# A change to a kernel

A Trainium2 kernel in raw Bass. Each change is traced through the code before it is run; then its result is given, and at the end why.

## The inputs

From the reference program:

~~~python
D_MODEL = 1024
BATCH = 1
SEQ = 128
DEPTH = 1
DEC_BATCH = 1
DEC_SEQ = 512
PAST_LEN = 128
GRID_W = 64
D_SSM = D_MODEL // 2
SSM_CH = 16
N_SSM_GROUPS = D_SSM // SSM_CH
SSM_STATE = 64
D_CONV = D_MODEL // 2
CONV_HEADS = 8
CONV_WIDTH = 3
D_MIX = D_SSM + D_CONV
D_IN = D_SSM + 3 * D_CONV
N_MOD = 6
PEER_HEADS = 8
PEER_NKEYS = 128
PEER_TOPK = 16
PEER_DQ = D_MODEL // 4
N_EXPERTS = PEER_NKEYS ** 2
TOKEN_BLOCK = 128
EPS = 1e-6
kernel_name = "hybrid_s5_shortconv_peer_diffusion_step"
~~~

The reference program's inputs, by name, type and shape:

~~~text
x_prompt: float32 [1, 128, 1024]
x_sample: float32 [1, 512, 1024]
state_ssm_re: float32 [1, 1, 2, 32, 64]
state_ssm_im: float32 [1, 1, 2, 32, 64]
c: float32 [1, 1024]
c_ctx: float32 [1024]
w_mod: float32 [1, 1024, 6144]
b_mod: float32 [1, 6144]
norm1_g: float32 [1, 1024]
norm2_g: float32 [1, 1024]
w_in: float32 [1, 1024, 2048]
lam_re: float32 [1, 2, 32, 64]
lam_im: float32 [1, 2, 32, 64]
log_dt: float32 [1, 2, 32]
b_re: float32 [1, 2, 32, 64, 16]
b_im: float32 [1, 2, 32, 64, 16]
c_re: float32 [1, 2, 32, 16, 64]
c_im: float32 [1, 2, 32, 16, 64]
d_skip: float32 [1, 512]
w_glu: float32 [1, 512, 512]
b_glu: float32 [1, 512]
conv_w: float32 [1, 3, 512]
conv_b: float32 [1, 512]
out_norm_g: float32 [1, 1024]
w_out: float32 [1, 1024, 1024]
w_query: float32 [1, 1024, 2048]
sub_keys: float32 [1, 2, 128, 128]
expert_u: float32 [1, 16384, 1024]
expert_v: float32 [1, 16384, 1024]
final_norm_g: float32 [1024]
~~~

## The kernel

This version passes the check below. Parts that the changes do not touch are left out, as marked.

~~~python
from contextlib import ExitStack
import concourse.bass as bass
from concourse import mybir
F32 = mybir.dt.float32
U32 = mybir.dt.uint32
I32 = mybir.dt.int32
ALU = mybir.AluOpType
ACT = mybir.ActivationFunctionType
AX = mybir.AxisListType
P = 128
D = 1024
KD = D // P
CTX = 128
LAT = 512
T = CTX + LAT
NBLK = T // P
ROW_W = 64
DS = D // 2
DC = D // 2
KS = DS // P
# ... lines 21 to 25 left out
NCC = CTX // Q
NCL = LAT // Q
NCH = NCC + NCL
NQ = 2 * NPAIR
NLAG = 2 * Q - 1
NMOD = 6
NMT = NMOD * KD
MCH = 2
HEADS = 8
TOPK = 16
# ... lines 36 to 41 stand in the diff
PI_IN = 3.1415925
C1 = 6.28125
C2 = 0.0019350051879882812
C3 = TWO_PI - C1 - C2
COL_BMOD = 0
COL_N1 = COL_BMOD + NMT
COL_N2 = COL_N1 + KD
COL_NF = COL_N2 + KD
# ... lines 50 to 54 left out
class Chain:
    def __init__(self, eng, sem, base=0):
        self.eng, self.sem, self.n, self.base = eng, sem, 0, base
    def __call__(self, *instructions, hold=False):
        for ins in instructions:
            self.n += 1
            ins.then_inc(self.sem, 1)
        self.eng.wait_ge(self.sem, self.n + self.base)
        if hold:
            self.eng.nop(nofuse=True)
def build(nc, xT, condT, cols, w_mod, w_u, w_tiles, w_o, ssm, bc, dskip, skT, w_query, table, y_out, st_out, kfull):
    ctx = ExitStack()
    with ctx:
        def sb(name, shape, dt=F32):
            return ctx.enter_context(nc.sbuf_tensor(name, shape, dt))
        def sem(name):
            return ctx.enter_context(nc.semaphore(name))
        bank = [ctx.enter_context(nc.psum_tensor(f"bank{i}", [P, 512], F32)) for i in range(8)]
        hT_r = sb("hT_r", [P, KD * T])
        x_r = sb("x_r", [P, KD * T])
        mix_r = sb("mix_r", [P, KD * T])
        r1 = sb("r1", [P, 17408])
        r2 = sb("r2", [P, 17408])
        hT = hT_r[:, :].rearrange("p (k t) -> p k t", k=KD)
# ... lines 79 to 86 left out
        cc_t = mix_r[:, 0:T]
        pr_t = mix_r[:, T:2 * T]
        cv_t = mix_r[:, 2 * T:3 * T]
        BPT = r1[:, 0:8192].rearrange("p (q r n) -> p q r n", q=NQ, r=2)
        CP = r1[:, 8192:17408].rearrange("p (r q j c) -> p r q j c", r=2, q=NQ, j=Q + 1)
        M = r1[:, 0:4096].rearrange("p (g x) -> p g x", g=NG)
        Hb = r1[:, 4096:4096 + NCH * 2 * NPAIR].rearrange("p (c r q) -> p c r q", c=NCH, r=2)
        wm = r2[:, 0:4096].rearrange("p (a k m) -> p a k m", a=2, k=KD)
        gT = r2[:, 0:KS * T].rearrange("p (k t) -> p k t", k=KS)
# ... lines 96 to 106 left out
        wo = r1[:, 0:8192].rearrange("p (m k c) -> p m k c", m=KD, k=KD)
        rs = r2[:, 15360:15360 + T]
        rs2 = r1[:, 16384:16384 + T]
        sq = [r2[:, 16000:16000 + T], r2[:, 16640:16640 + T]]
        sq2 = [r1[:, 8192:8192 + T], r1[:, 8192 + T:8192 + 2 * T]]
        rows = r1[:, 0:SLOTS * 2 * D].rearrange("p (s x) -> p s x", s=SLOTS)
        wq = r2[:, 0:KD * 2048].rearrange("p (k m) -> p k m", k=KD)
# ... lines 114 to 140 stand in the diff
        cond = sb("cond", [P, KD, 2])
        modT = sb("modT", [P, NMT, 2])
        modrow = sb("modrow", [64, MCH * P])
        gs = sb("gs", [P, KD, 2])
        ssmv = sb("ssmv", [P, 5, NQ])
        sv = sb("sv", [P, 12, NQ])
        kint = sb("kint", [P, NQ], I32)
        AR = sb("AR", [P, 2, NQ])
        AI = sb("AI", [P, 2, NQ])
        fin = sb("fin", [P, 2, NQ])
        scan_a = sb("scan_a", [P, 2, NQ])
        scan_b = sb("scan_b", [P, 2, NQ])
        sk = sb("sk", [P, 2, NKEY])
        eps_c = sb("eps_c", [P, 1])
        frs = sb("frs", [P, P])
        small = sb("small", [P, 4])
        i16 = sb("i16", [P, 2, TOPK], U32)
        pos = sb("pos", [P, TOPK], U32)
        ab = sb("ab", [P, TOPK, 2], U32)
        gidx = sb("gidx", [P, 2, TOPK], U32)
# ... lines 161 to 174 left out
        row_in = [sem(f"row_in{i}") for i in range(SLOTS)]
# ... lines 176 to 196 left out
        xs_ready = sem("xs_ready")
        h_ready = sem("h_ready")
# ... lines 199 to 216 left out
        y_ev = sem("y_ev")
        y_gelu = sem("y_gelu")
        gt_mm = sem("gt_mm")
        gt_ev = sem("gt_ev")
        glu_sig = sem("glu_sig")
        glu_ev = sem("glu_ev")
        mix_ready = sem("mix_ready")
# ... lines 224 to 242 stand in the diff
        x2_ready = sem("x2_ready")
        fsq_ready = sem("fsq_ready")
        fs_mm = sem("fs_mm")
        frt = sem("frt")
        out_ready = sem("out_ready")
        out_dma = sem("out_dma")
        fin_seq = sem("fin_seq")
# ... lines 250 to 253 left out
        assert NM2 % KS == 0 and NM_BODY == 4
        MOD_AT = [None, 0, 2]
        NCONV = 3 * KS
        CP_POOL = 20
        SQ_CONV, SQ_SSM, SQ_2 = KD, KD + KS, KD + 2 * KS
        RT_CONV, RT_SSM, RT_2 = 1, 1 + KS, 2 + KS
        XS_CONV, XS_SSM, XS_2 = KD, KD + KS, KD + KS + 1
# ... lines 261 to 268 stand in the diff
            CW = MCH * P
            sp.dma_start(cond[:, :, :], condT).then_inc(ld_cond, 16)
            sp.dma_start(colv[:, :], cols).then_inc(ld_cond, 16)
            sp.dma_start(ssmv[:, :, :], ssm).then_inc(ld_ssm, 16)
            sp.dma_start(bcs, bc).then_inc(ld_ssm, 16)
            for n in range(2):
                sp.dma_start(wm[:, n, :, :], w_mod_v[:, :, n * CW:(n + 1) * CW]).then_inc(wm_in[n], 16)
            sp.dma_start(hT, xT).then_inc(ld_x, 16)
# ... lines 277 to 306 left out
            for k in range(2, 6):
                sp.dma_start(wq[:, k, :], w_query[:, k, :]).then_inc(ld_wq, 16)
            sp.wait_ge(z_mm, NCONV + KS)
            sp.wait_ge(mix_ready, KS)
            for k in (6, 7):
                sp.dma_start(wq[:, k, :], w_query[:, k, :]).then_inc(ld_wq, 16)
            sp.wait_ge(glu_ev, KS)
            for k in (0, 1):
                sp.dma_start(wq[:, k, :], w_query[:, k, :]).then_inc(ld_wq, 16)
            for b in range(NBLK):
                sp.wait_ge(out_ready, b + 1)
                sp.dma_start(y_out[:, :, b * P:(b + 1) * P], peer.rearrange("p (k t) -> p k t", k=KD)).then_inc(out_dma, 16)
            sp.wait_ge(out_dma, 16 * NBLK)
# ... lines 320 to 322 left out
        def _(pe):
            mm = nc.tensor.matmul
# ... lines 325 to 347 left out
            def add_squares(first, k, count, w, s, b0, b1):
                pe.wait_ge(sq_ready, first + k + 1)
                mm(bank[b0][:, :], w[:, :], s[(first + k) % 2][:, CTX:T], start=(k == 0), stop=(k == count - 1))
                mm(bank[b1][:, 0:CTX], w[:, :], s[(first + k) % 2][:, 0:CTX], start=(k == 0), stop=(k == count - 1)).then_inc(sq_used, 1)
# ... lines 352 to 369 left out
            for s in range(0, Q, 2):
                if s >= 4:
                    pe.wait_ge(u_ev, s - 2)
                for k in range(KD):
                    if s == 0:
                        pe.wait_ge(h_ready, k + 1)
# ... lines 376 to 443 left out
            for g4 in range(NG // 4):
# ... lines 445 to 447 left out
                for j in range(4):
# ... lines 449 to 453 left out
                    for r in range(2):
                        mm(out, HH[rows_a, :, r, 0, pr], CP[rows_a, r, pr, 1:Q + 1, :].rearrange("p j c -> p (j c)"),
                           start=False, stop=False)
                        last = mm(out, Hb[rows_a, :, r, pr], CP[rows_a, r, NPAIR + pr, 0:Q, :].rearrange("p j c -> p (j c)"),
# ... lines 458 to 465 left out
            for n in range(2 * KS):
# ... lines 467 to 470 left out
                for j in range(4):
                    last = nc.tensor.transpose(bank[2 + n % 2][:, j * NCH:(j + 1) * NCH],
                                               Y[:, 4 * th + j, cb_ * P:(cb_ + 1) * P], ident[0:NCH, 0:NCH])
# ... lines 474 to 480 left out
            for m in range(KS):
                add_squares(SQ_SSM, m, KS, ones, sq2, 4, 5)
            def out_part(m, first, ks):
                for k in ks:
                    mm(bank[m % 2][:, :], wo[:, m, k, :], mix[:, k, CTX:T], start=first and k == ks[0], stop=not first and k == ks[-1])
                for k in ks:
                    last = mm(bank[2 + m % 2][:, 0:CTX], wo[:, m, k, :], mix[:, k, 0:CTX],
# ... lines 488 to 496 left out
            for m in range(KD):
                if m >= 2:
                    pe.wait_ge(x1_ready, 2 * (m - 1))
                    out_part(m, True, conv_half)
                out_part(m, False, ssm_half).then_inc(z_mm, 1)
                if m >= 1:
                    add_squares(SQ_2, m - 1, KD, ones, sq2, 4, 5)
            add_squares(SQ_2, KD - 1, KD, ones, sq2, 4, 5)
            def query(t):
# ... lines 506 to 553 stand in the diff
            pe.wait_ge(ld_wq, 16 * KD)
# ... lines 555 to 587 stand in the diff
        def _(act):
            A = nc.scalar.activation
            link = Chain(act, act_seq)
            act.wait_ge(ld_cond, 32)
            A(cond[:, :, :], cond[:, :, :], ACT.Silu).then_inc(silu_done, 1)
            act.wait_ge(ld_ssm, 32)
            A(sv[:, 0, :], ssmv[:, 2, :], ACT.Exp).then_inc(ssm_act, 1)
            act.wait_ge(ssm_dve, 1)
            A(sv[:, 3, :], sv[:, 1, :], ACT.Exp).then_inc(ssm_act, 1)
            act.wait_ge(ssm_dve, 2)
            A(sv[:, 6, :], sv[:, 4, :], ACT.Sin).then_inc(ssm_act, 1)
            A(sv[:, 7, :], sv[:, 5, :], ACT.Sin).then_inc(ssm_act, 1)
# ... lines 600 to 603 left out
            def mod_rows(chunk, a):
                act.wait_ge(mod_mm, chunk + 1)
                row = slice(32 * a, 32 * a + 2)
                A(modrow[row, :], bank[6 + a][row, 0:MCH * P], ACT.Copy).then_inc(mod_row, 1)
            def mod_take(chunk, a):
                act.wait_ge(mod_tr, chunk + 1)
                for m in range(MCH):
                    at = chunk * MCH + m
                    last = A(modT[:, bass.ds(at, 1), :].rearrange("p a c -> p (a c)"), bank[6 + a][:, MCH * P + 2 * m:MCH * P + 2 * m + 2],
                             ACT.Identity, bias=colv[:, bass.ds(at + COL_BMOD, 1)])
# ... lines 614 to 619 left out
            def take_input(g):
                act.wait_ge(bpt_mm, g + 1)
                A(BPT[:, 2 * g:2 * g + 2, :, :].rearrange("p q r n -> p (q r n)"), bank[4 + g % 2][:, :], ACT.Copy).then_inc(bpt_ev, 1)
            def square(src, place, s):
                if place >= 2:
                    act.wait_ge(sq_used, place - 1)
                A(s[place % 2], src, ACT.Square).then_inc(sq_ready, 1)
            def roots(used, o, b0, b1, width, xs):
                act.wait_ge(sq_used, used)
                if xs:
                    act.wait_ge(xs_ready, xs)
                A(o[:, 0:CTX], bank[b1][:, 0:CTX], ACT.Sqrt, scale=1.0 / width, bias=eps_c[:, 0:1]).then_inc(rms_act, 1)
                A(o[:, CTX:T], bank[b0][:, :], ACT.Sqrt, scale=1.0 / width, bias=eps_c[:, 0:1]).then_inc(rms_act, 1)
            def modulate(shift, k, c, lo, hi):
                return A(hT[:, k, lo:hi], hT[:, k, lo:hi], ACT.Identity, scale=gs[:, k, c:c + 1],
                         bias=modT[:, shift * KD + k, c:c + 1])
# ... lines 636 to 644 left out
            for k in range(KD):
                act.wait_ge(xs_ready, k + 1)
                modulate(0, k, 0, 0, CTX)
                modulate(0, k, 1, CTX, T).then_inc(h_ready, 1)
            def take_u(s):
                act.wait_ge(u_mm, s + 1)
                A(uc[:, :, s, :], bank[(s + 2) % 4][0:NCH, :].rearrange("p (g c) -> p g c", g=NG), ACT.Copy).then_inc(u_ev, 1)
# ... lines 652 to 660 left out
            for g4 in range(NG // 4):
                act.wait_ge(ut_mm, g4 + 1)
                A(U[:, 4 * g4:4 * g4 + 4, :].rearrange("p g c -> p (g c)"), bank[2 + g4 % 2][:, 0:4 * NCH], ACT.Copy).then_inc(ut_ev, 1)
# ... lines 664 to 682 left out
            with nc.scalar.Fori(0, KS) as i:
                act.wait_ge(z_mm, i * 3 + 1)
                act.wait_ge(ch_ev, i + 1)
                A(cc_t[:, CTX:T], bank[0][:, :], ACT.Copy)
                A(cc_t[:, 0:CTX], bank[3][:, 0:CTX], ACT.Copy).then_inc(cc_ev, 1)
# ... lines 688 to 694 left out
            A(Hb[:, 0:NCC, :, :], HH[:, NCC - 1::-1, :, 1, :], ACT.Copy).then_inc(hb_ready, 1)
            A(Hb[:, NCC:NCH, :, :], HH[:, NCH - 1:NCC - 1:-1, :, 1, :], ACT.Copy).then_inc(hb_ready, 1)
# ... lines 697 to 700 left out
            for m in range(KS):
                act.wait_ge(y_ev, 2 * m + 2)
                ym = Y[:, :, m * P:(m + 1) * P]
                A(ym, ym, ACT.Gelu_apprx_tanh).then_inc(y_gelu, 1)
            for n in range(2 * KS):
                act.wait_ge(gt_mm, n + 1)
                cb_, th = n // 2, n % 2
                A(gT[:, cb_, :].rearrange("p (c t) -> p t c", t=Q)[:, 4 * th:4 * th + 4, :],
                  bank[2 + n % 2][:, 0:4 * NCH].rearrange("p (t c) -> p t c", t=4), ACT.Copy).then_inc(gt_ev, 1)
            for m in range(KS):
                act.wait_ge(z_mm, NCONV + m + 1)
                A(mix[:, m, CTX:T], bank[m % 2][:, :], ACT.Sigmoid, bias=col(COL_BGLU + m)).then_inc(glu_sig, 1)
                A(mix[:, m, 0:CTX], bank[2 + m % 2][:, 0:CTX], ACT.Sigmoid, bias=col(COL_BGLU + m)).then_inc(glu_sig, 1)
# ... lines 714 to 718 left out
            for k in range(KD):
                act.wait_ge(x1_ready, 2 * k + 2)
                square(xt[:, k, :], SQ_2 + k, sq2)
            roots(SQ_2 + KD, rs2, 4, 5, D, XS_SSM + 1)
            act.wait_ge(mod_ready, 2)
            act.wait_ge(xs_ready, XS_2 + 1)
            for k in range(KD):
# ... lines 726 to 755 stand in the diff
                    act.wait_ge(out_dma, b * 16)
                A(peer[:, 0:512], bank[ACC[b % 2][0]][:, :], ACT.Copy)
                A(peer[:, 512:1024], bank[ACC[b % 2][1]][:, :], ACT.Copy).then_inc(peer_ev, 1)
            def final_square(b):
                act.wait_ge(x2_ready, b + 1)
                A(peer.rearrange("p (k t) -> p k t", k=KD), xt[:, :, b * P:(b + 1) * P], ACT.Square).then_inc(fsq_ready, 1)
# ... lines 762 to 791 stand in the diff
        @block.vector
        def _(dve):
            V = nc.vector
            link = Chain(dve, dve_seq)
            tt, ts, stt = V.tensor_tensor, V.tensor_scalar, V.scalar_tensor_tensor
            dve.wait_ge(ld_ssm, 32)
            dve.wait_ge(ssm_act, 1)
            lre, lim, dt = ssmv[:, 0, :], ssmv[:, 1, :], sv[:, 0, :]
            tt(sv[:, 1, :], lre, dt, ALU.mult).then_inc(ssm_dve, 1)
            link(tt(sv[:, 2, :], lim, dt, ALU.mult))
            link(ts(sv[:, 8, :], sv[:, 2, :], 1.0 / TWO_PI, None, ALU.mult))
            link(V.tensor_copy(kint[:, :], sv[:, 8, :]))
            link(V.tensor_copy(sv[:, 8, :], kint[:, :]))
            link(stt(sv[:, 4, :], sv[:, 8, :], -C1, sv[:, 2, :], ALU.mult, ALU.add))
            link(stt(sv[:, 4, :], sv[:, 8, :], -C2, sv[:, 4, :], ALU.mult, ALU.add))
            link(stt(sv[:, 4, :], sv[:, 8, :], -C3, sv[:, 4, :], ALU.mult, ALU.add))
            link(ts(sv[:, 5, :], sv[:, 4, :], TWO_PI / 4, None, ALU.add))
            link(ts(sv[:, 9, :], sv[:, 5, :], TWO_PI / 2, -TWO_PI, ALU.is_gt, ALU.mult))
            link(tt(sv[:, 5, :], sv[:, 5, :], sv[:, 9, :], ALU.add))
            link(ts(sv[:, 5, :], sv[:, 5, :], PI_IN, -PI_IN, ALU.min, ALU.max))
            ts(sv[:, 4, :], sv[:, 4, :], PI_IN, -PI_IN, ALU.min, ALU.max).then_inc(ssm_dve, 1)
            dve.wait_ge(ssm_act, 4)
            def cmul(o, a, b, t):
                link(tt(o[0], a[0], b[0], ALU.mult), tt(t, a[1], b[1], ALU.mult))
                link(tt(o[0], o[0], t, ALU.subtract))
                link(tt(o[1], a[0], b[1], ALU.mult), tt(t, a[1], b[0], ALU.mult))
                link(tt(o[1], o[1], t, ALU.add))
            link(V.memset(P9[:, 0, 0, :], 1.0), V.memset(P9[:, 0, 1, :], 0.0))
            link(tt(P9[:, 1, 0, :], sv[:, 3, :], sv[:, 7, :], ALU.mult),
                 tt(P9[:, 1, 1, :], sv[:, 3, :], sv[:, 6, :], ALU.mult))
            n = 1
            while n < Q:
                o = [P9[:, n + 1:2 * n + 1, r, :] for r in range(2)]
                x = [P9[:, n:n + 1, r, :].broadcast_to([P, n, NQ]) for r in range(2)]
# ... lines 826 to 828 left out
            link(*[V.tensor_copy(P9r[:, j, :, :], P9[:, Q - j, :, :]) for j in range(Q + 1)])
            link(V.tensor_copy(AR[:, 0, :], P9[:, Q, 0, :]), V.tensor_copy(AR[:, 1, :], P9[:, Q, 0, :]),
                 V.tensor_copy(AI[:, 1, :], P9[:, Q, 1, :]), ts(AI[:, 0, :], P9[:, Q, 1, :], -1.0, None, ALU.mult))
            V.tensor_copy(sv[:, 11, :], sv[:, 3, :]).then_inc(p9_ready, 1)
            link(ts(sv[:, 0, :], P9[:, 1, 0, :], -1.0, None, ALU.add))
            link(tt(sv[:, 1, :], lre, lre, ALU.mult), tt(sv[:, 2, :], lim, lim, ALU.mult))
            link(tt(sv[:, 1, :], sv[:, 1, :], sv[:, 2, :], ALU.add))
            link(V.reciprocal(sv[:, 2, :], sv[:, 1, :]))
            im = P9[:, 1, 1, :]
            link(tt(sv[:, 4, :], sv[:, 0, :], lre, ALU.mult), tt(sv[:, 5, :], im, lim, ALU.mult))
            link(tt(sv[:, 4, :], sv[:, 4, :], sv[:, 5, :], ALU.add))
            link(tt(sv[:, 6, :], im, lre, ALU.mult), tt(sv[:, 7, :], sv[:, 0, :], lim, ALU.mult))
            link(tt(sv[:, 6, :], sv[:, 6, :], sv[:, 7, :], ALU.subtract))
# ... lines 842 to 845 left out
            def chunk_inputs(d):
# ... lines 847 to 852 left out
                V.tensor_copy(sv[:, 9, :], sv[:, 4, :]).then_inc(bp_ready, 1)
            def gains(sc_at, g_at, turn):
                dve.wait_ge(mod_free, turn)
                g = colv[:, g_at:g_at + KD].rearrange("p (k a) -> p k a", a=1).broadcast_to([P, KD, 2])
                stt(gs[:, :, :], modT[:, sc_at * KD:(sc_at + 1) * KD, :], 1.0, g, ALU.add, ALU.mult).then_inc(mod_ready, 1)
# ... lines 858 to 863 left out
            for k in range(KD):
                tt(hT[:, k, :], hT[:, k, :], rs, ALU.mult).then_inc(xs_ready, 1)
# ... lines 866 to 879 left out
            V.tensor_copy(sv[:, 10, :], sv[:, 4, :]).then_inc(cp_ready, 1)
            dve.wait_ge(xs_ready, KD)
            link(V.memset(Bd, 0.0))
            V.tensor_copy(Bd[0:64, :, :, 0:GC], Bb[0:64, :, :, :]).then_inc(bb_ready, 1)
            V.tensor_copy(Bd[64:128, :, :, GC:2 * GC], Bb[64:128, :, :, :]).then_inc(bb_ready, 1)
            dve.wait_ge(ld_dsk, 16)
            dve.wait_ge(ut_mm, NG // 4)
            tt(uc, uc, dsk.rearrange("p (g a c) -> p g a c", g=NG, a=1).broadcast_to([NCH, NG, Q, GC]), ALU.mult).then_inc(ud_ready, 1)
# ... lines 888 to 902 left out
            with nc.vector.Fori(0, KS) as i:
# ... lines 904 to 908 left out
                tt(pr_t[:, 0:CTX], cc_t[:, 0:CTX], bank[4][:, 0:CTX], ALU.mult).then_inc(ch_ev, 1)
                dve.wait_ge(ch_ev, i + 2)
                cl(ts(cv_t, pr_t, w[1], colv[:, bass.ds(i + COL_CB, 1)], ALU.mult, ALU.add))
                for lo, hi, rw in ((0, CTX, CTX), (CTX, T, ROW_W)):
                    pv = pr_t[:, lo:hi].rearrange("p (r w) -> p r w", w=rw)
                    cv = cv_t[:, lo:hi].rearrange("p (r w) -> p r w", w=rw)
                    cl(stt(cv[:, :, 1:rw], pv[:, :, 0:rw - 1], w[0], cv[:, :, 1:rw], ALU.mult, ALU.add))
                    cl(stt(cv[:, :, 0:rw - 1], pv[:, :, 1:rw], w[2], cv[:, :, 0:rw - 1], ALU.mult, ALU.add))
                dve.wait_ge(z_mm, i * 3 + 3)
                out = mix[:, bass.ds(i + KS, 1), :].rearrange("p a t -> p (a t)")
                cl(tt(out[:, CTX:T], cv_t[:, CTX:T], bank[2][:, :], ALU.mult))
                while cl.n < STEP:
                    cl(tt(small[:, 2:3], eps_c[:, :], eps_c[:, :], ALU.mult))
                tt(out[:, 0:CTX], cv_t[:, 0:CTX], bank[5][:, 0:CTX], ALU.mult).then_inc(cb_ev, 1)
                dve.wait_ge(cb_ev, i + 2)
            dve.wait_ge(ud_ready, 1)
            for g4 in range(NG // 4):
                dve.wait_ge(y_mm, g4 + 1)
                for j in range(4):
                    g = 2 * (4 * (g4 // 2) + j) + g4 % 2
                    cj = slice(g * GC, (g + 1) * GC)
                    last = tt(Y[:, :, cj], bank[g4 % 2][0:NCH, j * P:(j + 1) * P].rearrange("p (t c) -> p t c", t=Q),
                              uc[:, g, :, :], ALU.add)
                last.then_inc(y_ev, 1)
                if g4 in NORM_AT:
# ... lines 934 to 937 left out
                    V.tensor_copy(small[:, 2:3], eps_c[:, :]).then_inc(xs_ready, 1)
            dve.wait_ge(gt_ev, 2 * KS)
            for m in range(KS):
                dve.wait_ge(glu_sig, 2 * (m + 1))
                tt(mix[:, m, :], mix[:, m, :], gT[:, m, :], ALU.mult).then_inc(glu_ev, 1)
# ... lines 943 to 946 left out
            V.tensor_copy(small[:, 2:3], eps_c[:, :]).then_inc(xs_ready, 1)
            gains(4, COL_N2, NMT // MCH + 2)
            dve.wait_ge(ld_x2, 16)
            for m in range(KD):
                dve.wait_ge(z_mm, NCONV + KS + m + 1)
                g1 = modT[:, 2 * KD + m, :]
                stt(xt[:, m, CTX:T], bank[m % 2][:, :], g1[:, 1:2], xt[:, m, CTX:T], ALU.mult, ALU.add).then_inc(x1_ready, 1)
                stt(xt[:, m, 0:CTX], bank[2 + m % 2][:, 0:CTX], g1[:, 0:1], xt[:, m, 0:CTX], ALU.mult, ALU.add).then_inc(x1_ready, 1)
            dve.wait_ge(x1_ready, 2 * KD)
            unroot(rs2, RT_2, 0)
            tt(hT[:, :, 0:CTX], xt[:, :, 0:CTX], rs2[:, 0:CTX].rearrange("p (a t) -> p a t", a=1).broadcast_to([P, KD, CTX]),
               ALU.mult).then_inc(xs_ready, 1)
# ... lines 959 to 968 stand in the diff
                cl(*[V.max(m16[:, h, 0:8], sc[:, h, :]) for h in range(2)], hold=True)
                cl(*[V.max_index(i16[:, h, 0:8], m16[:, h, 0:8], sc[:, h, :]) for h in range(2)],
                   *[V.match_replace(sc2[:, h, :], m16[:, h, 0:8], sc[:, h, :], NEG) for h in range(2)], hold=True)
            def next_keys(cl, t):
                cl(*[V.max(m16[:, h, 8:16], sc2[:, h, :]) for h in range(2)], hold=True)
                cl(*[V.max_index(i16[:, h, 8:16], m16[:, h, 8:16], sc2[:, h, :]) for h in range(2)])
            def best_sums(cl, t):
                c2 = cand.rearrange("p (a b) -> p a b", a=TOPK)
                cl(tt(c2, m16[:, 0, :].rearrange("p (a b) -> p a b", b=1).broadcast_to([P, TOPK, TOPK]),
                      m16[:, 1, :].rearrange("p (a b) -> p a b", a=1).broadcast_to([P, TOPK, TOPK]), ALU.add), hold=True)
                cl(V.max(top[:, 0:8], cand), hold=True)
                cl(V.max_index(pos[:, 0:8], top[:, 0:8], cand), V.match_replace(cand2, top[:, 0:8], cand, NEG), hold=True)
            def next_sums(cl, t):
                cl(V.max(top[:, 8:16], cand2), ts(small[:, 0:1], top[:, 0:1], -1.0, None, ALU.mult), hold=True)
                V.max_index(pos[:, 8:16], top[:, 8:16], cand2).then_inc(cand_ready, 1)
                dve.wait_ge(cand_ready, t + 1)
            def match_places(cl, t):
                cl(ts(ab[:, :, 0], pos[:, :], 4, None, ALU.logical_shift_right), ts(ab[:, :, 1], pos[:, :], 15, None, ALU.bitwise_and),
                   ts(i12[:, 0, :], i16[:, 0, :], float(NKEY), None, ALU.mult), V.tensor_copy(i12[:, 1, :], i16[:, 1, :]))
                cl(tt(e4, ab[:, :, :].rearrange("p k (h j) -> p k h j", j=1).broadcast_to([P, TOPK, 2, TOPK]),
# ... lines 989 to 1023 stand in the diff
                xb = xt[:, :, b * P:(b + 1) * P]
                dve.wait_ge(frt, b + 1)
                fl(V.reciprocal(frs[:, :], frs[:, :]))
# ... lines 1027 to 1064 stand in the diff
            for q4 in range(0, CP_POOL, 4):
                q = slice(q4, q4 + 4)
                w = P9 if q4 < NPAIR else P9r
                J = Q + 1
                pw = [w[:, :, r, q].rearrange("p s (q a) -> p q s a", a=1).broadcast_to([P, 4, J, GC]) for r in range(2)]
                cv = [bcs[:, 2 + r, q, :].rearrange("p q (a c) -> p q a c", a=1).broadcast_to([P, 4, J, GC]) for r in range(2)]
                o = [CP[:, r, q, :, :] for r in range(2)]
                T_ = G_.tensor_tensor
# ... lines 1073 to 1075 left out
                link(T_(o[1], o[1], tp, ALU.add))
                link(G_.tensor_scalar(o[1], o[1], -1.0, None, ALU.mult))
            G_.memset(scan_a[:, :, :], 0.0).then_inc(cp_ready, 1)
            pool.wait_ge(s_ev, 16)
            pool.wait_ge(cp_ready, 2)
            link(G_.tensor_copy(fin[:, :, :], HHs[:, NCC, :, :]))
            link(G_.tensor_copy(HHs[:, NCC, :, :], ssmv[:, 3:5, :]), G_.memset(HHs[:, 0, :, :], 0.0))
            def step(cl, prev, cur, hold):
                cl(G_.tensor_tensor(scan_a[:, :, :], prev, AR[:, :, :], ALU.mult),
                   G_.tensor_tensor(scan_b[:, 0, :], prev[:, 1, :], AI[:, 0, :], ALU.mult),
                   G_.tensor_tensor(scan_b[:, 1, :], prev[:, 0, :], AI[:, 1, :], ALU.mult), hold=hold)
                cl(G_.tensor_tensor(scan_a[:, :, :], scan_a[:, :, :], cur, ALU.add), hold=hold)
                cl(G_.tensor_tensor(cur, scan_a[:, :, :], scan_b[:, :, :], ALU.add), hold=hold)
            def at(slot):
                return HHs[:, bass.ds(slot, 1), :, :].rearrange("p a r x -> p (a r) x")
            base, STEP_OPS = link.n, 5
            for first, steps in ((0, NCC - 1), (NCC, NCL - 1)):
                with nc.gpsimd.Fori(0, steps // 3) as i:
                    cl = Chain(pool, pool_seq, i * (3 * STEP_OPS) + base)
                    for j in range(3):
                        step(cl, at(i * 3 + (first + j)), at(i * 3 + (first + j + 1)), True)
                base += steps * STEP_OPS
            link.n = base
# ... lines 1099 to 1105 stand in the diff
                    pool.wait_ge(v_done, G * TOPK + (k + 1))
                    pool.nop(nofuse=True)
                    G_.indirect_dma_start(rows[:, k % SLOTS, :], None, table,
                                          bass.IndirectOffsetOnAxis(gidx[:, e, k:k + 1], 0)).then_inc(row_in[k % SLOTS], 16)
    return nc
def _layout(i):
    import numpy as np
    def colt(v):
        return np.asarray(v).reshape(-1, P).T
    a = {k: np.asarray(v) for k, v in i.items()}
    x = np.concatenate([a["x_prompt"][0], a["x_sample"][0]], axis=0)
    out = {"xT": x.reshape(T, KD, P).transpose(2, 1, 0)}
# ... lines 1118 to 1135 left out
    dt = np.broadcast_to(a["log_dt"][0][:, :, None], (2, NG, NS))
# ... lines 1137 to 1139 left out
    out["dskip"] = np.broadcast_to(a["d_skip"][0][None], (NCH, DS))
# ... lines 1141 to 1144 left out
def kernel(**inputs):
# ... lines 1146 to 1151 left out
    args.append(nc.dram_tensor("y_out", (P, KD, T), F32, kind="ExternalOutput").ap())
# ... lines 1153 to 1160 left out
~~~

## The check

Each version is built for the chip and then run in the instruction-level simulator with its race detector on. The run must end, and the outputs must be finite and agree with the reference within bounds. A version can fail by a data race, a semaphore race, a deadlock, NaN or inf, wrong values, a read of memory that it has not written, or a refusal by the build. The simulator fills memory that was never written with NaN and refuses most reads of bytes that still belong to an earlier tile. The race detector takes semaphore waits and drains, with what follows from them, as order. Queue order serves between TensorE's matmuls and transposes, except in the row-tile case below; on another engine it does not order a compute instruction's write after an earlier compute instruction's read, whatever the distance. It also counts as data races, when nothing orders them, two engines on one PSUM bank and 32-partition quadrant, reads included; two matmuls from different row tiles of one tiling mode into one bank and quadrant; and two Pool instructions in which different Q7 cores both read or both write the same 16 partitions, the cores being counted from each operand's start partition. A wait on an engine's compute instruction covers its earlier compute instructions. Most reads of SBUF or PSUM bytes last written under another tensor's name are refused, padding included.

## Change 1, to the kernel above

~~~diff
--- before.py
+++ after.py
@@ -36,6 +36,8 @@
 NKEY = 128
 DQ = 256
 SLOTS = 8
+TG = 32
+NTG = P // TG
 EPS = 1e-6
 NEG = -3.0e38
 TWO_PI = 6.283185307179586
@@ -114,27 +116,25 @@
         peer = r2[:, 16384:17408]
         def mx(a, n):
             return mix_r[:, a:a + n]
-        h2c = [mx(0, 1024), mx(1024, 1024)]
-        q_s = mx(2048, 256)
-        qT = mx(2304, 256).rearrange("p (h t) -> p h t", h=2)
-        sc = mx(2560, 256).rearrange("p (h n) -> p h n", h=2)
-        sc2 = mx(2816, 256).rearrange("p (h n) -> p h n", h=2)
-        cand = mx(3072, 256)
-        cand2 = mx(3328, 256)
-        eq = mx(3584, 512)
-        diag = mx(4096, 512).rearrange("p (a m) -> p a m", a=4)
-        m16 = mx(4608, 32).rearrange("p (h n) -> p h n", h=2)
-        i12 = mx(4640, 32).rearrange("p (h n) -> p h n", h=2)
-        e16 = mx(4672, 16)
-        top = mx(4688, 16)
-        hid = mx(4704, 32).rearrange("p (a n) -> p a n", a=2)
-        gel = mx(4736, 32).rearrange("p (a n) -> p a n", a=2)
-        gate = mx(4768, 32).rearrange("p (a n) -> p a n", a=2)
-        g2b = mx(4800, NBLK * KD).rearrange("p (b k) -> p b k", b=NBLK)
-        idf = mx(4848, TOPK)
+        h2r = [mx(0, 1024), mx(1024, 1024), mx(2048, 1024), r1[:, 16384:17408]]
+        qT = mx(3072, 256).rearrange("p (h t) -> p h t", h=2)
+        sc = mx(3328, 256).rearrange("p (h n) -> p h n", h=2)
+        sc2 = mx(3584, 256).rearrange("p (h n) -> p h n", h=2)
+        cand = mx(3840, 256)
+        cand2 = mx(4096, 256)
+        eq = mx(4352, 512)
+        m16 = mx(4864, 32).rearrange("p (h n) -> p h n", h=2)
+        i12 = mx(4896, 32).rearrange("p (h n) -> p h n", h=2)
+        e16 = mx(4928, 16)
+        top = mx(4944, 16)
+        hid = mx(4960, 32).rearrange("p (a n) -> p a n", a=2)
+        gel = mx(4992, 32).rearrange("p (a n) -> p a n", a=2)
+        gate = mx(5024, 32).rearrange("p (a n) -> p a n", a=2)
+        gi = mx(5056, 32).rearrange("p (a n) -> p a n", a=2)
         ident = sb("ident", [P, P])
         ones = sb("ones", [P, P])
-        zeros = sb("zeros", [P, P])
+        fold = sb("fold", [P, TG])
+        wgt = sb("wgt", [P, 2, NTG, TG])
         headones = sb("headones", [P, P])
         iota = sb("iota", [P, TOPK])
         colv = sb("colv", [P, NCOL])
@@ -224,19 +224,20 @@
         x1_ready = sem("x1_ready")
         q_mm = sem("q_mm")
         q_ev = sem("q_ev")
-        qt_mm = sem("qt_mm")
-        qt_ev = sem("qt_ev")
+        gi_ready = sem("gi_ready")
+        gi_mm = sem("gi_mm")
         sc_mm = sem("sc_mm")
         sc_ev = sem("sc_ev")
         cand_ready = sem("cand_ready")
         exp_done = sem("exp_done")
         topk_done = sem("topk_done")
         topk_seq = sem("topk_seq")
+        act_done = sem("act_done")
         h2c_mm = sem("h2c_mm")
         h2c_ready = sem("h2c_ready")
         dot_done = sem("dot_done")
         gelu_done = sem("gelu_done")
-        diag_ready = sem("diag_ready")
+        wgt_ready = sem("wgt_ready")
         v_done = sem("v_done")
         peer_ev = sem("peer_ev")
         pt_mm = sem("pt_mm")
@@ -261,8 +262,8 @@
         block = ctx.enter_context(nc.Block())
         NORM_AT = [1, 3, 5, 6]
         TOPK_AT = 4
-        EXP_AT = TOPK_AT + 3
         ACC = [(0, 1), (6, 7)]
+        NALL = NBLK * HEADS
         @block.sync
         def _(sp):
             w_mod_v = w_mod.rearrange("(k p) m -> p k m", p=P)
@@ -506,48 +507,55 @@
                 blk, col0 = t // HEADS, (t % HEADS) * DQ
                 if t:
                     pe.wait_ge(sc_ev, t)
-                for k in range(KD):
-                    if t == 0:
-                        pe.wait_ge(h_ready, KD + k + 1)
-                    last = mm(bank[2][:, 0:DQ], hT[:, k, blk * P:(blk + 1) * P], wq[:, k, col0:col0 + DQ],
-                              start=(k == 0), stop=(k == KD - 1))
+                for h in range(2):
+                    for k in range(KD):
+                        if t == 0 and h == 0:
+                            pe.wait_ge(h_ready, KD + k + 1)
+                        last = mm(bank[2][:, h * P:(h + 1) * P], wq[:, k, col0 + h * P:col0 + (h + 1) * P], hT[:, k, blk * P:(blk + 1) * P],
+                                  start=(k == 0), stop=(k == KD - 1))
                 last.then_inc(q_mm, 1)
-            def query_turn(t):
+            def scores(t):
                 pe.wait_ge(q_ev, t + 1)
-                for h in range(2):
-                    last = nc.tensor.transpose(bank[3][:, h * P:(h + 1) * P], q_s[:, h * P:(h + 1) * P], ident[:, :])
-                last.then_inc(qt_mm, 1)
-            def scores(t):
-                pe.wait_ge(qt_ev, t + 1)
                 for h in range(2):
                     last = mm(bank[2][:, DQ + h * P:DQ + (h + 1) * P], qT[:, h, :], sk[:, h, :], start=True, stop=True)
                 last.then_inc(sc_mm, 1)
-            def add_rows(G, k):
-                pe.wait_ge(diag_ready, G * TOPK + k + 1)
+            def spread_experts(t):
+                pe.wait_ge(gi_ready, t + 1)
+                for s in range(4):
+                    for tg in range(NTG):
+                        last = mm(bank[3][TG * s:TG * s + TG, 8 * tg:8 * tg + 8], ident[:, TG * tg:TG * tg + TG], gi[:, :, 4 * s:4 * s + 4],
+                                  start=True, stop=True)
+                last.then_inc(gi_mm, 1)
+            def add_rows(G, g):
+                pe.wait_ge(wgt_ready, 4 * G + g + 1)
                 for h in range(2):
-                    last = mm(bank[ACC[G // HEADS % 2][h]][:, :], diag[:, k % 4, :], rows[:, k % SLOTS, D + h * 512:D + (h + 1) * 512],
-                              start=False, stop=False, skip_group_check=True)
-                last.then_inc(v_done, 1)
+                    for tg in range(NTG):
+                        s = (4 * g + tg) % SLOTS
+                        last = mm(bank[ACC[G // HEADS % 2][h]][TG * tg:TG * tg + TG, :], wgt[:, g % 2, tg, :],
+                                  rows[:, s, D + h * 512:D + (h + 1) * 512],
+                                  start=(G % HEADS == 0 and g == 0), stop=(G % HEADS == HEADS - 1 and g == 3))
+                        if h:
+                            last.then_inc(v_done, 1)
             def turn_hidden(b):
                 if b >= 2:
                     pe.wait_ge(x2_ready, b - 1)
-                for k in range(KD):
-                    last = nc.tensor.transpose(bank[4 + k // 4][:, (k % 4) * P:(k % 4 + 1) * P], hT[:, k, b * P:(b + 1) * P], ident[:, :])
-                last.then_inc(h2c_mm, 1)
-            def clear(b):
-                if b >= 2:
-                    pe.wait_ge(peer_ev, b - 1)
-                for h in range(2):
-                    for j in range(4):
-                        mm(bank[ACC[b % 2][h]][:, j * P:(j + 1) * P], zeros[:, :], zeros[:, :], start=(j == 0), stop=False, skip_group_check=True)
+                for tg in range(NTG):
+                    pe.wait_ge(h2c_ready, NTG * b + tg)
+                    for k in range(KD):
+                        t0 = b * P + tg * TG
+                        for s in range(4):
+                            last = mm(bank[4 + k // 4][TG * s:TG * s + TG, (k % 4) * P:(k % 4 + 1) * P], hT[:, k, t0:t0 + TG], ident[:, :],
+                                      start=True, stop=True)
+                    last.then_inc(h2c_mm, 1)
             def turn_sums(b):
                 pe.wait_ge(peer_ev, b + 1)
-                pe.wait_ge(h2c_ready, min(b + 2, NBLK))
+                pe.wait_ge(h2c_ready, NTG * min(b + 2, NBLK))
                 for k in range(KD):
                     last = nc.tensor.transpose(bank[4 + k // 4][:, (k % 4) * P:(k % 4 + 1) * P], peer[:, k * P:(k + 1) * P], ident[:, :])
                 last.then_inc(pt_mm, 1)
             def final_squares(b):
                 pe.wait_ge(fsq_ready, b + 1)
+                pe.wait_ge(topk_done, min(b * HEADS + HEADS + 2, NALL))
                 for k in range(KD):
                     last = mm(bank[3][:, DQ:DQ + P], ones[:, :], peer[:, k * P:(k + 1) * P], start=(k == 0), stop=(k == KD - 1))
                 last.then_inc(fs_mm, 1)
@@ -555,33 +563,28 @@
             pe.wait_ge(ld_sk, 16)
             pe.wait_ge(x1_ready, 2 * KD)
             query(0)
-            query_turn(0)
             scores(0)
+            pe.wait_ge(h_ready, 3 * KD)
             turn_hidden(0)
-            clear(0)
-            for G in range(NBLK * HEADS):
+            spread_experts(0)
+            for G in range(NALL):
                 b, head = G // HEADS, G % HEADS
                 t = G + 1
-                ahead = t < NBLK * HEADS
-                for k in range(TOPK):
-                    if k == 0 and ahead:
-                        if t == HEADS:
-                            pe.wait_ge(h_ready, 3 * KD)
-                        query(t)
-                    add_rows(G, k)
-                    if k == 0 and ahead:
-                        query_turn(t)
-                    if k == 1 and ahead:
-                        scores(t)
-                    if head == 0 and b and k == 5:
+                if t < NALL:
+                    query(t)
+                    scores(t)
+                for g in range(4):
+                    if g == 0 and head == 0 and b >= 2:
+                        pe.wait_ge(peer_ev, b - 1)
+                    if g == 3 and head == HEADS - 1 and b < NBLK - 1:
+                        turn_hidden(b + 1)
+                    if g == 3 and t < NALL:
+                        spread_experts(t)
+                    add_rows(G, g)
+                    if head == 0 and b and g == 1:
                         turn_sums(b - 1)
-                    if head == 1 and b and k == 3:
+                    if head == 1 and b and g == 0:
                         final_squares(b - 1)
-                    if head == HEADS - 1 and b < NBLK - 1:
-                        if k == 4:
-                            turn_hidden(b + 1)
-                        if k == 10:
-                            clear(b + 1)
             turn_sums(NBLK - 1)
             final_squares(NBLK - 1)
         @block.scalar
@@ -726,30 +729,24 @@
                 modulate(3, k, 0, 0, CTX).then_inc(h_ready, 1)
             def take_q(t):
                 act.wait_ge(q_mm, t + 1)
-                A(q_s, bank[2][:, 0:DQ], ACT.Copy).then_inc(q_ev, 1)
-            def take_qt(t):
-                act.wait_ge(qt_mm, t + 1)
-                A(qT.rearrange("p h t -> p (h t)"), bank[3][:, 0:DQ], ACT.Copy).then_inc(qt_ev, 1)
+                A(qT.rearrange("p h t -> p (h t)"), bank[2][:, 0:DQ], ACT.Copy).then_inc(q_ev, 1)
             def take_scores(t):
                 act.wait_ge(sc_mm, t + 1)
+                if t:
+                    act.wait_ge(cand_ready, t)
                 A(sc.rearrange("p h t -> p (h t)"), bank[2][:, DQ:2 * DQ], ACT.Copy).then_inc(sc_ev, 1)
             def exps(t):
                 act.wait_ge(cand_ready, t + 1)
                 A(e16, top, ACT.Exp, bias=small[:, 0:1], accum_out=small[:, 1:2]).then_inc(exp_done, 1)
-            def gelu(G, par, k):
-                act.wait_ge(dot_done, G * TOPK + (k + 1))
-                A(gel[:, par, k:k + 1], hid[:, par, k:k + 1], ACT.Gelu_apprx_tanh).then_inc(gelu_done, 1)
-            take_q(0)
-            take_qt(0)
-            take_scores(0)
-            for k in range(KD):
-                act.wait_ge(xs_ready, XS_2 + 1 + k + 1)
-                modulate(3, k, 1, CTX, T).then_inc(h_ready, 1)
-            exps(0)
-            def take_hidden(b):
-                act.wait_ge(h2c_mm, b + 1)
-                A(h2c[b % 2][:, 0:512], bank[4][:, :], ACT.Copy)
-                A(h2c[b % 2][:, 512:1024], bank[5][:, :], ACT.Copy).then_inc(h2c_ready, 1)
+            def gelu(G, par, g):
+                act.wait_ge(dot_done, G * TOPK + 4 * g + 4)
+                A(gel[:, par, 4 * g:4 * g + 4], hid[:, par, 4 * g:4 * g + 4], ACT.Gelu_apprx_tanh).then_inc(gelu_done, 1)
+            def take_hidden(b, tg):
+                act.wait_ge(h2c_mm, NTG * b + tg + 1)
+                if b:
+                    act.wait_ge(dot_done, (b * HEADS - 1) * TOPK + 12 + tg + 1)
+                A(h2r[tg][:, 0:512], bank[4][:, :], ACT.Copy)
+                A(h2r[tg][:, 512:1024], bank[5][:, :], ACT.Copy).then_inc(h2c_ready, 1)
             def take_sums(b):
                 act.wait_ge(v_done, (b + 1) * HEADS * TOPK + SLOTS)
                 if b:
@@ -762,30 +759,37 @@
             def final_root(b):
                 act.wait_ge(fs_mm, b + 1)
                 A(frs[:, :], bank[3][:, DQ:DQ + P], ACT.Sqrt, scale=1.0 / D, bias=eps_c[:, 0:1]).then_inc(frt, 1)
-            take_hidden(0)
-            for G in range(NBLK * HEADS):
+            take_q(0)
+            take_scores(0)
+            for k in range(KD):
+                act.wait_ge(xs_ready, XS_2 + 1 + k + 1)
+                modulate(3, k, 1, CTX, T).then_inc(h_ready, 1)
+            exps(0)
+            for tg in range(NTG):
+                take_hidden(0, tg)
+            for G in range(NALL):
                 b, head = G // HEADS, G % HEADS
                 e, t = G % 2, G + 1
-                for k in range(TOPK):
-                    gelu(G, e, k)
-                    if t < NBLK * HEADS:
-                        if k == 0:
-                            take_q(t)
-                        if k == 1:
-                            take_qt(t)
-                        if k == 2:
-                            take_scores(t)
-                        if k == EXP_AT - 1:
-                            exps(t)
-                    if head == 0 and b and k == 3:
+                more = t < NALL
+                if more:
+                    take_q(t)
+                    take_scores(t)
+                for g in range(4):
+                    if g == 1 and more:
+                        exps(t)
+                    if g == 3 and head == HEADS - 1 and b < NBLK - 1:
+                        for tg in range(NTG - 1):
+                            take_hidden(b + 1, tg)
+                    gelu(G, e, g)
+                    if g == 3 and head == HEADS - 1 and b < NBLK - 1:
+                        take_hidden(b + 1, NTG - 1)
+                    if head == 0 and b and g == 0:
                         take_sums(b - 1)
                     if head == 1 and b:
-                        if k == 0:
+                        if g == 0:
                             final_square(b - 1)
-                        if k == 9:
+                        if g == 2:
                             final_root(b - 1)
-                    if head == HEADS - 1 and b < NBLK - 1 and k == 8:
-                        take_hidden(b + 1)
             take_sums(NBLK - 1)
             final_square(NBLK - 1)
             final_root(NBLK - 1)
@@ -959,10 +963,7 @@
             unroot(rs2, RT_2, 1)
             for k in range(KD):
                 tt(hT[:, k, CTX:T], xt[:, k, CTX:T], rs2[:, CTX:T], ALU.mult).then_inc(xs_ready, 1)
-            for b in range(NBLK):
-                last = V.tensor_copy(g2b[:, b, :], modT[:, 5 * KD:6 * KD, min(b, 1)])
-            link(last)
-            NT = 26
+            NT = 25
             def best_keys(cl, t):
                 dve.wait_ge(sc_ev, t + 1)
                 dve.nop(nofuse=True)
@@ -989,35 +990,46 @@
                       iota[:, :].rearrange("p (k h j) -> p k h j", k=1, h=1).broadcast_to([P, TOPK, 2, TOPK]), ALU.is_equal))
             def experts_and_gates(cl, t, par):
                 cl(tt(e4, e4, i12.rearrange("p (k h) j -> p k h j", k=1).broadcast_to([P, TOPK, 2, TOPK]), ALU.mult))
-                cl(V.tensor_reduce(idf, eq.rearrange("p (k x) -> p k x", k=TOPK), AX.X, ALU.add))
-                cl(V.tensor_copy(gidx[:, par, :], idf))
+                if t:
+                    dve.wait_ge(gi_mm, t)
+                cl(V.tensor_reduce(gi[:, 1, :], eq.rearrange("p (k x) -> p k x", k=TOPK), AX.X, ALU.add))
                 dve.wait_ge(exp_done, t + 1)
                 cl(V.reciprocal(small[:, 3:4], small[:, 1:2]))
-                cl(ts(gate[:, par, :], e16, small[:, 3:4], None, ALU.mult))
-                V.tensor_copy(small[:, 2:3], small[:, 3:4]).then_inc(topk_done, 1)
+                ts(gi[:, 0, :], e16, small[:, 3:4], None, ALU.mult).then_inc(gi_ready, 1)
+            def take_experts(cl, t, par):
+                dve.wait_ge(gi_mm, t + 1)
+                out = bank[3][:, 0:2 * TOPK].rearrange("p (g a k) -> p a k g", g=NTG, a=2)
+                cl(V.tensor_copy(gate[:, par, :].rearrange("p (k g) -> p k g", g=NTG), out[:, 0]))
+                V.tensor_copy(gidx[:, par, :].rearrange("p (k g) -> p k g", g=NTG), out[:, 1]).then_inc(topk_done, 1)
             def topk_stage(cl, t, par, n):
-                if n < 5:
-                    (best_keys, next_keys, best_sums, next_sums, match_places)[n](cl, t)
-                else:
-                    experts_and_gates(cl, t, par)
+                (best_keys, next_keys, best_sums, next_sums, match_places)[n](cl, t)
             e4 = eq.rearrange("p (k h j) -> p k h j", k=TOPK, h=2)
             def dot(G, par, k):
-                s = k % SLOTS
+                s, tg = k % SLOTS, k % NTG
+                if G % HEADS == 0 and k < NTG:
+                    dve.wait_ge(h2c_ready, G // HEADS * NTG + tg + 1)
                 dve.wait_ge(row_in[s], G * 32 + (k // SLOTS + 1) * 16)
-                V.tensor_tensor_reduce(rows[:, s, 0:D], rows[:, s, 0:D], h2c[G // HEADS % 2], 1.0, 0.0, ALU.mult, ALU.add,
+                V.tensor_tensor_reduce(rows[:, s, 0:D], rows[:, s, 0:D], h2r[tg], 1.0, 0.0, ALU.mult, ALU.add,
                                        hid[:, par, k:k + 1]).then_inc(dot_done, 1)
-            def make_diag(G, par, k):
-                dve.wait_ge(gelu_done, G * TOPK + (k + 1))
-                dve.wait_ge(v_done, G * TOPK + (k + SLOTS - 3))
-                ts(diag[:, k % 4, :], ident[:, :], gel[:, par, k:k + 1], gate[:, par, k:k + 1], ALU.mult, ALU.mult).then_inc(diag_ready, 1)
+            def weigh(G, par, g):
+                n = 4 * G + g
+                wl = Chain(dve, act_done, n)
+                dve.wait_ge(gelu_done, n + 1)
+                a = gel[:, par, 4 * g:4 * g + 4]
+                wl(tt(a, a, gate[:, par, 4 * g:4 * g + 4], ALU.mult))
+                if n >= 2:
+                    dve.wait_ge(v_done, 4 * (n - 1) + SLOTS)
+                tt(wgt[:, g % 2, :, :], fold[:, :].rearrange("p (a m) -> p a m", a=1).broadcast_to([P, NTG, TG]),
+                   a.rearrange("p (g m) -> p g m", m=1).broadcast_to([P, NTG, TG]), ALU.mult).then_inc(wgt_ready, 1)
             pk = peer.rearrange("p (k t) -> p k t", k=KD)
             nf = colv[:, COL_NF:COL_NF + KD].rearrange("p (k a) -> p k a", a=1).broadcast_to([P, KD, P])
             def final_add(b):
                 fl = Chain(dve, fin_seq, b * 4)
                 xb = xt[:, :, b * P:(b + 1) * P]
                 dve.wait_ge(pt_mm, b + 1)
+                g2 = modT[:, 5 * KD:6 * KD, min(b, 1):min(b, 1) + 1]
                 fl(*[tt(pk[:, 4 * h:4 * h + 4, :], bank[4 + h][:, :].rearrange("p (k t) -> p k t", k=4),
-                        g2b[:, b, 4 * h:4 * h + 4].rearrange("p (k c) -> p k c", c=1).broadcast_to([P, 4, P]), ALU.mult) for h in range(2)])
+                        g2[:, 4 * h:4 * h + 4, :].broadcast_to([P, 4, P]), ALU.mult) for h in range(2)])
                 tt(xb, xb, pk, ALU.add).then_inc(x2_ready, 1)
             def final_norm(b):
                 fl = Chain(dve, fin_seq, b * 4 + 2)
@@ -1027,38 +1039,45 @@
                 fl(tt(pk, xb, frs[:, :].rearrange("p (a t) -> p a t", a=1).broadcast_to([P, KD, P]), ALU.mult))
                 tt(pk, pk, nf, ALU.mult).then_inc(out_ready, 1)
             cl = Chain(dve, topk_seq)
-            for n in range(6):
+            for n in range(5):
                 topk_stage(cl, 0, 0, n)
+            experts_and_gates(cl, 0, 0)
+            take_experts(cl, 0, 0)
             assert cl.n == NT, cl.n
-            for G in range(NBLK * HEADS):
+            for G in range(NALL):
                 b, head = G // HEADS, G % HEADS
                 e, t = G % 2, G + 1
                 cl = Chain(dve, topk_seq, t * NT)
-                if head == 0:
-                    dve.wait_ge(h2c_ready, b + 1)
-                    dve.nop(nofuse=True)
                 for k in range(TOPK):
-                    if t < NBLK * HEADS and TOPK_AT <= k < TOPK_AT + 6:
-                        topk_stage(cl, t, 1 - e, k - TOPK_AT)
+                    if t < NALL:
+                        if TOPK_AT <= k < TOPK_AT + 5:
+                            topk_stage(cl, t, 1 - e, k - TOPK_AT)
+                        if k == TOPK_AT + 5:
+                            experts_and_gates(cl, t, 1 - e)
+                        if k == TOPK_AT + 8:
+                            take_experts(cl, t, 1 - e)
                     dot(G, e, k)
-                    if k:
-                        make_diag(G, e, k - 1)
+                    if k % 4 == 1 and G * 4 + k // 4:
+                        weigh(*((G, e, k // 4 - 1) if k > 4 else (G - 1, 1 - e, 3)))
                     if head == 0 and b and k == 11:
                         final_add(b - 1)
-                    if head == 1 and b and k == 12:
+                    if head == 1 and b and k == 13:
                         final_norm(b - 1)
-                make_diag(G, e, TOPK - 1)
+            weigh(NALL - 1, 1, 3)
             final_add(NBLK - 1)
             final_norm(NBLK - 1)
         @block.gpsimd
         def _(pool):
             G_ = nc.gpsimd
             link = Chain(pool, pool_seq)
-            link(G_.memset(ident[:, :], 0.0), G_.memset(ones[:, :], 1.0), G_.memset(zeros[:, :], 0.0),
+            link(G_.memset(ident[:, :], 0.0), G_.memset(ones[:, :], 1.0),
                  G_.memset(headones[:, :], 0.0), G_.memset(eps_c[:, :], EPS))
             link(G_.affine_select(out=ident[:, :], in_=ident[:, :], compare_op=ALU.not_equal, fill=1.0, base=0,
                                   pattern=[[-1, P]], channel_multiplier=1))
             link(G_.memset(headones[0:64, 0:64], 1.0), G_.memset(headones[64:128, 64:128], 1.0))
+            link(G_.tensor_tensor(fold[:, :], ident[:, 0:TG], ident[:, TG:2 * TG], ALU.add))
+            for j in range(2, NTG):
+                link(G_.tensor_tensor(fold[:, :], fold[:, :], ident[:, j * TG:(j + 1) * TG], ALU.add))
             G_.iota(iota[:, :], [[1, TOPK]], base=0, channel_multiplier=0, allow_small_or_imprecise_dtypes=True).then_inc(consts, 1)
             pool.wait_ge(p9_ready, 1)
             pool.wait_ge(ld_ssm, 32)
@@ -1099,7 +1118,7 @@
             step(link, HHs[:, NCC - 1, :, :], fin[:, :, :], False)
             G_.memset(scan_a[:, :, :], 0.0).then_inc(scan_seq, 1)
             pool.sem_inc(v_done, SLOTS)
-            for G in range(NBLK * HEADS):
+            for G in range(NALL):
                 e = G % 2
                 pool.wait_ge(topk_done, G + 1)
                 for k in range(TOPK):
~~~

### Trace

1. The diff, in order.
 - Constants: `TG = 32`, `NTG = 4`. `EXP_AT` goes, `NALL = 32` comes.
 - Views of `mix_r`: `h2r` (three 1024-wide views, plus `r1[:, 16384:17408]`), then `qT`, `sc`, `sc2`, `cand`, `cand2`, `eq`, the small tiles and `gi`. `diag`, `g2b`, `idf`, `q_s` and `zeros` go. `fold` and `wgt` are new tensors.
 - Semaphores: `gi_ready`, `gi_mm`, `act_done` and `wgt_ready` come. `qt_mm`, `qt_ev` and `diag_ready` go.
 - PE: `query` writes qT directly into bank 2. `spread_experts` writes bank 3. `add_rows` takes four slots per group into 32-partition pieces. `turn_hidden` runs per tg. The main loop is regrouped from 16 k to 4 g.
 - ACT: `take_q`, `take_scores`, `gelu` per group, `take_hidden(b, tg)`, and a new loop order.
 - DVE: `NT = 25`, `take_experts`, `dot`, `weigh`, and a new loop schedule.
 - Pool: `fold` is built; the loop bound becomes `NALL`.

2. Views. The last `mix_r` view is `gi`, 5056 + 32 = 5088, and `mix_r` has 8 × 640 = 5120. `rows` spans 8 × 2048 = 16384 columns of r1, so `h2r[3]` begins where `rows` ends. It overlaps `rs2` (16384 to 17024). Could ACT overwrite `rs2` while DVE reads it? ACT first waits `xs_ready` up to `XS_2 + 1 + 8`, which the last DVE reader of `rs2` increments, and only then runs `take_hidden(0, 3)`. Closed by that wait.

3. `fold`. Pool sums four 32-column blocks of `ident`, each add closed by `link`. So fold[p, m] = 1 where p % 32 == m. The `consts` increment comes after the links. Each Pool core stays on its own partitions.

4. Index layout. `spread_experts` puts gi[32tg + j, a, 4s + kk] at bank 3, partition 32s + j, column 8tg + 4a + kk. `take_experts` reads `(g a k) -> p a k g` and stores slot 4kk + tg. Slot k therefore holds token 32(k % 4) + j, which is what `dot` takes from `h2r[k % NTG]`: `turn_hidden` copies those 32 tokens to all four partition quarters. `add_rows` folds the quarters into partitions 32tg onward with start only at the first group of a block, and per the Trainium skill's PSUM page a starting matmul clears bits per bank and quadrant, so the four tg starts do not disturb each other. The values agree.

5. Chain count. best_keys 6, next_keys 4, best_sums 4, next_sums 2, match_places 5, experts_and_gates 3, take_experts 1: 25, equal to `NT`. The assert holds.

6. Bank 2 and `sc`. `query(t)` waits `sc_ev` t, and `scores(t)` waits `q_ev` t + 1, so ACT has finished reading before PE writes again. `take_scores(t)` waits `cand_ready` t, which follows every DVE read of `sc` and of the previous t. Closed.

7. Start-up, G not yet begun. PE: query(0), scores(0), `h_ready` 24, turn_hidden(0), spread_experts(0). ACT: take_q(0), take_scores(0), the modulates, exps(0), then take_hidden(0, 0..3). DVE runs stages 0 to 4, giving `cand_ready` 1. exps(0) gives `exp_done` 1 and DVE raises `gi_ready` to 1. turn_hidden's waits of `h2c_ready` 0, 1, 2, 3 are met by ACT. `gi_mm` becomes 1, `take_experts(0)` passes, `topk_done` = 1. Start-up ends.

8. G = 0 on PE, t = 1: query(1) and scores(1) pass. Then g = 0: `add_rows(0, 0)` waits `wgt_ready` 1. g = 1: 2. g = 2: 3. Only at g = 3 comes `spread_experts(1)`, by
 `if g == 3 and t < NALL: spread_experts(t)`
 and then `add_rows(0, 3)`. So `gi_mm` reaches 2 only after PE has passed `wgt_ready` 3.

9. G = 0 on DVE. `weigh` runs `if k % 4 == 1 and G * 4 + k // 4`:
 - k = 1: 0, skipped.
 - k = 5: weigh(0, 0), `wgt_ready` 1.
 - k = 9: weigh(0, 1), `wgt_ready` 2.
 - k = 13: weigh(0, 2), `wgt_ready` 3.

 Top-k stages for t = 1 run at k = 4 to 8, experts_and_gates at k = 9 (it waits `gi_mm` 1, already met, and `exp_done` 2, given by ACT at g = 1 once gelu(0, 0) has run). `gi_ready` becomes 2. At k = TOPK_AT + 8 = 12, ahead of dot(12), `take_experts` issues `dve.wait_ge(gi_mm, t + 1)`, that is `gi_mm` >= 2.

10. Is `gi_mm` 2 reachable while DVE stands at k = 12? PE must pass `add_rows(0, 2)`, which waits `wgt_ready` 4·0 + 2 + 1 = 3. DVE has given 2, and its third increment is at k = 13, behind the blocked wait on the same queue. Only `weigh` increments `wgt_ready`, and only `spread_experts` increments `gi_mm`. The cycle closes: DVE at k = 12 waits for PE, and PE at g = 2 waits for DVE at k = 13.

11. Could either engine reach these points differently? ACT needs `dot_done` 4 and 8 for gelu(0, 0) and (0, 1), both supplied by k = 7. Pool's rows k = 8 to 11 need `v_done` 9 to 12 from add_rows(0, 0), which follows weigh at k = 5. So both engines do arrive at the blocked waits, and no schedule avoids them. ACT then stops at gelu(0, 2), which needs `dot_done` 12. That is met, since dots 0 to 11 are done, but weigh(0, 2) stays unissued. gelu(0, 3) wants 16 and blocks.

12. Other places, briefly. At head 1 of later blocks ACT's `final_root` reads bank 3 after gelu(G, 2), while PE's spread_experts(G + 1) writes bank 3 with no wait on `frt`; a bank conflict seems possible there. It first arises at G = 9, long after G = 0. In the first head, `gel`, `wgt` and `hid` reuse is covered by `act_done`, `gelu_done` and `v_done`.

13. Weighing. The cycle of steps 8 to 10 is certain at G = 0, on every schedule, with `gi_mm` at 1 against 2 and `wgt_ready` at 2 against 3. The possible bank 3 conflict lies behind it and is not reached. No fault earlier than it was found in the printed lines. The forecast is a deadlock.

Verdict before the run: it deadlocks (chance of passing: 3 in 100).

### Result

The version deadlocked.

~~~text
DeadlockException: Deadlock detected!
simulate(): machine quiescent with 49 timeline(s) still parked — deadlock:
  core 0 I-11618: parked on SemWait { wait: SyncWait { sync_type: semaphore, id: 179, ant_name: Some("topk_done"), wait_mode: sem_ge_imm, wait_value: Some(2), wait_reg: None }, receive_overhead_ns: 8 }
  core 0 I-152: parked on SemWait { wait: SyncWait { sync_type: semaphore, id: 194, ant_name: Some("out_ready"), wait_mode: sem_ge_imm, wait_value: Some(1), wait_reg: None }, receive_overhead_ns: 0 }
  core 0 I-1656: parked on SemWait { wait: SyncWait { sync_type: semaphore, id: 186, ant_name: Some("wgt_ready"), wait_mode: sem_ge_imm, wait_value: Some(3), wait_reg: None }, receive_overhead_ns: 29 }
[cut]
~~~

## Trying a fix

Steps 8 to 10 found it: PE is parked on `wgt_ready` 3 and Pool on `topk_done` 2; the message's cut hides `gi_mm`. The spread must precede `add_rows(G, 2)`. Step 12's bank 3 overlap is real too, so head 1's spread must wait for `frt`.

~~~diff
--- before.py
+++ after.py
@@ -579,5 +579,7 @@
                     if g == 3 and head == HEADS - 1 and b < NBLK - 1:
                         turn_hidden(b + 1)
-                    if g == 3 and t < NALL:
+                    if g == 2 and t < NALL:
+                        if head == 1 and b:
+                            pe.wait_ge(frt, b)
                         spread_experts(t)
                     add_rows(G, g)
~~~

`spread_experts(t)` now needs `wgt_ready` 4G + 2 and `gi_ready` t + 1, both raised at k = 9, before `take_experts` at k = 12. It also leaves the spread ahead of `turn_hidden`, which needs dot 14. The `frt` wait needs `gelu(G, 2)`, hence dot 11, so it closes no new cycle. Everything after G = 0 runs for the first time; a hidden race in the untested schedule is the remaining risk. Chance of passing: 82 in 100.

The patched version passed the check.

The run confirms a finished, race-free, correct simulator run; the patched version was not run on a chip. The `g == 2` line cures the deadlock. The `frt` wait, not tested alone, gives up overlap of `final_root` with the head 1 spread, and of `add_rows(G, 2)` behind it.

"The spread must precede `add_rows(G, 2)`" is too strong: `take_experts` moved to k = 15, after `weigh(G, 2)` and dot 14, would also break the cycle.

## Why change 1 failed

The deciding rule comes from the code: an engine's stream stops at its wait, and here each semaphore's one producer stands behind the other engine's wait. Before the change DVE computed `gidx` by itself, with no trip through PE, so no such circle existed. A chip, not run, would hang as well: the hang page of the Trainium skill names unsatisfiable semaphore waits as a cause.

The trace in hindsight. The forecast was right, and steps 8 to 10 decided it.

Two phrases are false. Step 11 says "ACT then stops at gelu(0, 2)". That call needs `dot_done` 12 and dots 0 to 11 are done, so it runs; ACT parks at gelu(0, 3), with 12 of 16 dots. Step 1 says "`NALL = 32` comes". T is 640 and P is 128, so `NBLK` is 5 and `NALL` is 40; the cycle at G = 0 does not depend on it.

Step 12's bank 3 conflict from G = 9 was never reached in the failing run, and no run tested it alone. In the printed lines of the failing version nothing orders `final_root`'s read against `spread_experts(10)`. Before the change `final_norm`'s wait on `frt` stood ahead of the `diag_ready` increment that the next bank 3 write, in `query_turn`, came behind. The patched version orders the pair by `pe.wait_ge(frt, b)`.

To carry over. When a producer is added to or moved within one engine's stream, list the waits it stands behind and check that none of the increments they need comes, directly or through other engines, behind the consumer's own wait on that producer.
